# A change to a kernel

A Trainium2 kernel in Tile. Each change is traced through the code before it is run; then its result is given, and at the end why.

## The inputs

From the reference program:

~~~python
D_MODEL = 1024
BATCH = 1
SEQ = 256
DEPTH = 1
D_MIX = D_MODEL
C_CONV = D_MIX // 4
C_POOL = D_MIX // 4
C_ATTN = D_MIX - C_CONV - C_POOL
DIFF_HEADS = 4
DIFF_HEAD_DIM = C_ATTN // (2 * DIFF_HEADS)
CONV_WIDTH = 31
POOL_WINDOWS = (2, 4, 8, 16)
POOL_GROUP = C_POOL // len(POOL_WINDOWS)
N_IN = 2 * C_CONV + C_POOL + 3 * C_ATTN
N_EXPERT_GROUPS = 4
EXPERTS_PER_GROUP = 4
N_EXPERTS = N_EXPERT_GROUPS * EXPERTS_PER_GROUP
D_EXPERT = D_MODEL // 4
MOE_TOP_K = 2
ATTN_BLOCK = 128
NORM_EPS = 1e-6
DEPTH_2 = 2
HEAD_DIM = 64
A_Q_HEADS = 8
A_KV_HEADS = 2
WINDOW = 128
B_HEADS = 8
WIN_ROWS = 8
WIN_COLS = 16
QCOLS = 16
KCOLS = QCOLS + WIN_COLS
C_Q_HEADS = 8
C_KV_HEADS = 2
A_Q = A_Q_HEADS * HEAD_DIM
A_KV = A_KV_HEADS * HEAD_DIM
B_W = B_HEADS * HEAD_DIM
C_Q = C_Q_HEADS * HEAD_DIM
C_KV = C_KV_HEADS * HEAD_DIM
BRANCH_WIDTH = A_Q
N_BRANCH = 3
IN_SIZES = (A_Q, A_KV, A_KV, B_W, B_W, B_W, C_Q, C_KV, C_KV, N_BRANCH * D_MODEL)
D_FF = 2816
META = 16
BLOCK = 128
def setup_inputs(seed=0):
    out = dict(first_inputs(seed))
    for name, value in second_inputs(seed + 1).items():
        if name != "x":
            out[name + "_2"] = value
    return out
def setup_inputs(seed=0):
    import zlib
    import numpy as np
    out = dict(_drawn_inputs(seed))
    spreads = {}
    factors = {'conv_b': 3.695,
     'conv_ln_g': 4.726,
     'conv_ln_b': 7.047,
     'conv_pw_b': 3.74,
     'pool_scale': 3.844,
     'q_norm_g': 4.844,
     'k_norm_g': 4.341,
     'router_g_b': 8.0,
     'router_e_b': 8.0,
     'ffn1_norm_2': 6.122,
     'mix_norm_2': 8.0,
     'sink_a_2': 8.0,
     'rpb_b_2': 6.469,
     'qnorm_c_2': 8.0,
     'knorm_c_2': 8.0,
     'ffn2_norm_2': 6.295,
     'final_norm_2': 2.726}
    for name, (base, spread) in spreads.items():
        noise = np.random.default_rng([zlib.crc32(name.encode()), seed]).standard_normal(out[name].shape)
        drawn = base * np.exp(spread * noise) if base else spread * noise
        out[name] = __import__('jax').numpy.asarray(drawn.astype(out[name].dtype))
    for name, factor in factors.items():
        out[name] = (out[name] * factor).astype(out[name].dtype)
    return out
~~~

## The kernel

This version passes the check below. Parts that the changes do not touch are left out, as marked.

~~~python
from contextlib import ExitStack
import numpy as np
import concourse.bass as bass
from concourse import mybir
F32 = mybir.dt.float32
F32R = mybir.dt.float32r
I32 = mybir.dt.int32
AF = mybir.ActivationFunctionType
ALU = mybir.AluOpType
AX = mybir.AxisListType
PSUM = bass.MemoryType.PSUM
D = 1024
KC = 8
S = 256
META = 16
T = S + META
# ... lines 17 to 22 left out
HD = 64
RSQRT_MAGIC = float(0x5F3759DF)
LAM_INIT = 0.8 - 0.6 * float(np.exp(0.0))
# ... lines 26 to 28 left out
def order(ms, kc, first):
    out = [(k, m) for k in range(kc) for m in ms[:first]]
    for m in ms[first:]:
        out += [(k, m) for k in range(kc)]
    return out
FFN_IN_MS = [m for c in range(FC) for m in (c, FC + c)]
Z_MS = (
    [("ka", 0), ("qa", 0), ("va", 0), ("qa", 1), ("qa", 2), ("qa", 3)]
    + [(n, i) for i in range(4) for n in ("kb", "qb", "vb")]
    + [("g", m) for m in range(4)]
    + [("kc", 0), ("qc", 0), ("qc", 1), ("qc", 2), ("qc", 3), ("vc", 0)]
    + [("g", m) for m in range(4, 24)]
# ... lines 41 to 46 stand in the diff
        out += [("in", e)] if e < 16 else []
        out += [("down", e - 1)] if e else []
    return out
def z_columns():
    pair = lambda o, i: np.concatenate([np.arange(o + 64 * h, o + 64 * h + 64) for h in (i, i + 4)])
    run = lambda o, i: np.arange(o + 128 * i, o + 128 * i + 128)
    qa, ka, va, qb, kb, vb, qc, kc, vc, g = np.cumsum([0, 512, 128, 128, 512, 512, 512, 512, 128, 128])
    out = []
    for n, i in Z_MS:
        if n in ("qa", "qc"):
            out.append(pair(qa if n == "qa" else qc, i))
        else:
# ... lines 59 to 65 stand in the diff
    return out
def section_starts():
    out, t = {}, 0
    for n, c in sections():
# ... lines 70 to 73 left out
def cut(w, plan, rows=None, cols=None):
    kc, nm = w.shape[0] // 128, w.shape[1] // 128
    t = w.reshape(kc, 128, nm, 128).transpose(0, 2, 1, 3)
    return t[[k for k, m in plan], [m for k, m in plan]]
def lay_stream(i):
    st = section_starts()
    n_units = -(-st["end"] // UNIT)
    out = np.zeros((n_units, 128, UNIT, 128), np.float32)
    def put(name, tiles):
        t0, o = st[name], 0
        while o < len(tiles):
            u, s = divmod(t0 + o, UNIT)
            n = min(UNIT - s, len(tiles) - o)
            out[u, :, s:s + n] = tiles[o:o + n].transpose(1, 0, 2)
            o += n
    w1 = i["w_in"][0]
    plan = order(range(14), KC, 4)
    put("w1a", cut(w1, [(k, W1_COL[m]) for k, m in plan]))
    put("w1v", cut(w1, [(k, m) for k in range(KC) for m in range(14, 18)]))
    put("pw", cut(i["conv_pw_w"][0], order(range(2), 2, 0)))
    pool = np.zeros((2, 128, 128), np.float32)
    for g in range(4):
# ... lines 96 to 102 stand in the diff
            w = np.concatenate([i["w_gate"][0, e], i["w_up"][0, e]], 1)
            parts.append(cut(w, [(k, m) for k in range(KC) for m in range(4)]))
        else:
            parts.append(cut(i["w_down"][0, e], [(f, m) for f in range(2) for m in range(8)]))
    put("moe", np.concatenate(parts))
    cols = np.concatenate(z_columns())
    hp = np.concatenate([np.arange(64 * h, 64 * h + 64) for c in range(4) for h in (c, c + 4)])
    for l in range(2):
        for f in (1, 2):
            put(f"f{f}i{l}", cut(i[f"ffn{f}_w_in_2"][l], order(FFN_IN_MS, KC, 4)))
            put(f"f{f}o{l}", cut(i[f"ffn{f}_w_out_2"][l], order(range(8), FC, 0)))
        put(f"z{l}", cut(i["w_in_2"][l][:, cols], order(range(len(Z_MS)), KC, 4)))
# ... lines 115 to 125 left out
def lay_params(i):
    parts, at = [], 0
    def add(name, a):
        nonlocal at
        PARAMS[name] = (at, a.shape[1])
        parts.append(a)
        at += a.shape[1]
# ... lines 133 to 149 left out
    lam = np.zeros((128, 4), np.float32)
# ... lines 151 to 166 left out
def shared_tables():
    out = {}
    def add(name, a):
        out[name] = np.asarray(a)
# ... lines 171 to 204 left out
    half = np.zeros((128, 2))
# ... lines 206 to 212 left out
    sel = np.zeros((10, 5, 128))
# ... lines 214 to 218 left out
def block1_tables():
# ... lines 220 to 222 left out
        for qc in range(2):
# ... lines 224 to 229 left out
    sel = np.zeros((16, 8, 128))
    for c in range(8):
        for r in range(2):
            sel[2 * c + r, c, 64 * r:64 * r + 64] = 1
    out["sel"] = sel.reshape(16, 1024)
    return out
def moe_tables():
    return {
        "down": np.broadcast_to(np.arange(N_GROUPS, 0, -1)[None], (128, N_GROUPS)),
# ... lines 239 to 245 stand in the diff
    for _name, _a in _set.items():
        TABLES[_name] = (_at, _a.shape[1])
        _at += _a.shape[1]
def lay_tables(which):
    out = np.zeros((128, sum(a.shape[1] for a in TABLE_SETS[which].values())), np.float32)
    for name, a in TABLE_SETS[which].items():
        o, n = TABLES[name]
        out[:a.shape[0], o:o + n] = a
    return out
class Stream:
    def __init__(self, nc, src, first, last, wraw, wh, wl, depth, ahead):
        self.nc, self.src, self.depth, self.ahead = nc, src, depth, ahead
        self.wraw, self.wh, self.wl = wraw, wh, wl
# ... lines 259 to 261 left out
        self.raw, self.parts = {}, {}
    def load_to(self, n):
        while self.loaded < n and self.loaded * UNIT < self.last:
            t = self.wraw.tile([128, UNIT * 128], F32, name="raw")
            self.nc.sync.dma_start(t, self.src[self.loaded])
            self.raw[self.loaded] = t
            self.loaded += 1
# ... lines 269 to 296 left out
class Weave:
    def __init__(self):
        self.now, self.due = 0, []
    def after(self, ticks, fn):
        self.due.append((self.now + ticks, fn))
# ... lines 302 to 309 left out
    def run(self, fill, events, first, last):
        done = 0
        for _ in fill:
            self.tick()
            if self.now >= first:
                want = len(events) * (self.now + 1 - first) / (last - first)
                while done < min(len(events), int(want)) and events[done]():
                    done += 1
        while done < len(events) or self.due:
            if done < len(events) and events[done]():
                done += 1
            self.tick()
class Kernel:
    def __init__(self, ctx, tc, a):
# ... lines 324 to 326 left out
        self.const = pool("const", 1)
        self.act = pool("act", 1)
        self.tmp = pool("tmp", 2)
        self.tiny = pool("tiny", 4)
        self.mm = pool("mm", 4, space=PSUM)
        self.ps = pool("ps", 1, space=PSUM)
        self.starts = section_starts()
        self.stream = Stream(self.nc, a["stream"], 0, self.starts["end"], pool("wraw", 4), pool("wh", 9), pool("wl", 8), 4, 6)
# ... lines 335 to 347 stand in the diff
            nc.vector.tensor_scalar(self.nsink[:, 9 * l + 8:9 * l + 9], self.param(f"sinkm{l}"), -1.0, None, op0=ALU.mult)
    def weight(self, t):
        h, l = self.stream.chunk(t // CHUNK)
        s = slice(t % CHUNK * 128, t % CHUNK * 128 + 128)
        return h[:, s], l[:, s]
    def weight4(self, t):
        return self.stream.chunk(t // CHUNK)
    def mm_w(self, out, xh, xl, wh, wl, start, stop):
        mm = self.nc.tensor.matmul
        mm(out, xl, wh, start=start, stop=False)
        mm(out, xh, wh, start=False, stop=False)
        mm(out, xh, wl, start=False, stop=stop)
    def mm3(self, out, t, xh, xl, start, stop):
        h, l = self.weight(t)
        mm = self.nc.tensor.matmul
# ... lines 363 to 375 stand in the diff
            seen[m] += 1
            if seen[m] == kc:
                evac(m, acc.pop(m))
                if not every:
                    yield m
            if every and (i + 1) % every == 0:
# ... lines 382 to 388 stand in the diff
    def rsqrt(self, src, shape, mul, name):
        v = self.nc.vector
        a = self.tiny.tile(shape, F32, name=name + "a", tag="rs_a")
        y = self.tiny.tile(shape, F32, name=name + "y", tag="rs_y")
        h = self.tiny.tile(shape, F32, name=name + "h", tag="rs_h")
        t = self.tiny.tile(shape, F32, name=name + "t", tag="rs_t")
        v.tensor_scalar(a, src, mul, EPS, op0=ALU.mult, op1=ALU.add)
        v.tensor_scalar(y.bitcast(I32), a.bitcast(I32), -0.5, RSQRT_MAGIC, op0=ALU.mult, op1=ALU.add)
        v.tensor_scalar(h, a, -0.5, None, op0=ALU.mult)
        for _ in range(3):
            v.tensor_mul(t, y, y)
            v.tensor_mul(t, t, h)
            v.scalar_tensor_tensor(y, t, 1.5, y, op0=ALU.add, op1=ALU.mult)
        return y
    def norm_chunk(self, k, n, gain):
# ... lines 404 to 406 left out
        xh, xl = self.cur
# ... lines 408 to 412 left out
    def square_chunk(self, k, n):
        nc = self.nc
        x = self.X[:, k, :n]
        if k == 0:
            self.sq = self.tmp.tile([128, T], F32, name="sqacc", bufs=1)[:, :n]
# ... lines 418 to 427 left out
            nc.tensor.matmul(p[:, j:j + 1], self.sq[:, c:c + 128], self.table("ones")[:, :1], start=True, stop=True)
        w = len(cuts)
        return self.rsqrt(p[:, :w], [128, w], 1.0 / D, "nr")
    def spread(self, y, n):
        nc = self.nc
        dg = self.tmp.tile([128, T], F32, name="dg", tag="sq1")
        ident = self.table("ident")
        for j in range(2):
            nc.vector.tensor_scalar(dg[:, 128 * j:128 * j + 128], ident, y[:, j:j + 1], None, op0=ALU.mult)
        if n > S:
            nc.vector.tensor_scalar(dg[:, S:T], ident[:, 112:128], y[:, 2:3], None, op0=ALU.mult)
        b = self.ps.tile([128, 512], F32, name="pb", tag="t", bufs=2)[:, :n]
        nc.tensor.matmul(b, self.table("ones"), dg[:, :n], start=True, stop=True)
        return b
    def norm_rows(self, n):
        self.rtok = self.norm_tok(n)
# ... lines 444 to 446 left out
    def new_parts(self):
        self.cur = tuple(self.act.tile([128, KC, T], F32R, name=n) for n in ("xh", "xl"))
    def ffn(self, f, l, n, gain, n_next):
        nc = self.nc
        xh, xl = self.cur
# ... lines 452 to 455 left out
        def evac(m, p):
# ... lines 457 to 459 left out
                g = self.tmp.tile([128, T], F32, name="t2")[:, :n]
# ... lines 461 to 470 left out
        for _ in self.linear(f"f{f}i{l}", order(FFN_IN_MS, KC, 4), KC, lambda k: xh[:, k, :n], lambda k: xl[:, k, :n], n, evac):
# ... lines 472 to 479 left out
        for _ in self.linear(f"f{f}o{l}", order(range(8), FC, 0), FC, lambda k: ah[:, k, :n], lambda k: al[:, k, :n], n, evac2):
            pass
    def block2(self, first=False):
        nc = self.nc
        with ExitStack() as ctx:
# ... lines 485 to 492 left out
            for l in range(2):
                n = T if l == 0 else S
                self.ffn(1, l, T, f"mix_norm{l}", T)
                Mixer(self, l, n, *self.cur).run(lambda k: self.norm_chunk(k, n, f"ffn2_norm{l}"))
                self.ffn(2, l, n, "ffn1_norm1" if l == 0 else None, n)
            rb = self.norm_rows(S)
            out = self.act.tile([128, KC, S], F32, name="out", tag="xh")
            for k in range(KC):
                nc.vector.scalar_tensor_tensor(out[:, k], self.X[:, k, :S], self.param("final_norm", k), rb,
# ... lines 502 to 504 left out
class Block1:
    def __init__(self, K):
        self.K, self.nc = K, K.nc
    def run(self):
# ... lines 509 to 519 stand in the diff
        return self.p1.tile(shape, dt, name=name)
# ... lines 521 to 541 stand in the diff
        nc.tensor.matmul(p[:, :2], K.table("ones"), self.prod, start=True, stop=True)
        e = self.one([128, 2], "lam_e")
        nc.scalar.activation(e, p[:, :2], AF.Exp)
        self.nlam = self.one([128, 1], "nlam")
        nc.vector.scalar_tensor_tensor(self.nlam, e[:, 1:2], -LAM_INIT, e[:, 0:1], op0=ALU.add, op1=ALU.subtract)
# ... lines 547 to 555 stand in the diff
        self.cv = [self.one([128, S], f"cv{c}") for c in range(2)]
# ... lines 557 to 572 stand in the diff
            h, l = K.weight4(t + 4 * k)
# ... lines 574 to 584 stand in the diff
        kind, i = W1_KIND[m]
        if kind == "a":
            self.av[i] = z = K.tmp.tile([128, T], F32, name="t3")[:, :S]
            nc.vector.scalar_tensor_tensor(z, p, 0.5, rb, op0=ALU.mult, op1=ALU.mult)
        elif kind == "ag":
# ... lines 590 to 596 stand in the diff
            nc.vector.tensor_mul(z[:, 16:], p, rb)
            self.pool_mix(i, z)
# ... lines 599 to 628 stand in the diff
        d = K.tmp.tile([128, T], F32, name="t4")[:, :S]
        cur, w = z, 1
        sums = []
        while w < (4 if c == 0 else 16):
            nxt = self.p2.tile([128, 16 + S], F32, name=f"win{w}", bufs=1)
            g.memset(nxt[:, :16], 0.0)
            g.tensor_add(nxt[:, 16:], cur[:, 16:], cur[:, 16 - w:16 + S - w])
            cur, w = nxt, 2 * w
            sums.append(nxt)
        inv = self.table("count")[:, S * c:S * c + S]
# ... lines 639 to 642 left out
        self.two(("pool", c), d)
    def two(self, key, x):
        K, nc = self.K, self.nc
        h = self.one([128, S], f"{key[0]}{key[1]}h", F32R)
        l = self.one([128, S], f"{key[0]}{key[1]}l", F32R)
        nc.scalar.activation(h, x, AF.Copy)
        nc.vector.tensor_sub(l, x, h.bitcast(F32))
        self.qk[key] = h, l
    def conv_steps(self):
        K, nc = self.K, self.nc
        for j in range(31):
            for c in range(2):
                y, u = self.cv[c], self.u[c][:, j:j + S]
                w = K.param("conv_w", 31 * c + j)
                if j == 0:
                    nc.vector.tensor_scalar(y, u, w, K.param("conv_b", c), op0=ALU.mult, op1=ALU.add)
                else:
                    nc.vector.scalar_tensor_tensor(y, u, w, y, op0=ALU.mult, op1=ALU.add)
# ... lines 661 to 688 stand in the diff
        nc.scalar.activation(h, p, AF.Identity, scale=scale, bias=bias)
        if isinstance(bias, float):
# ... lines 691 to 749 stand in the diff
        mx = K.tiny.tile([128, 2], F32, name="m")
        sm = K.tiny.tile([128, 2], F32, name="s")
        for m in range(2):
            nc.vector.tensor_tensor_reduce(out=P[:, m, :w], in0=sc[:, m, :w], in1=self.table(f"alibi{h}{qc}"), scale=-1.0,
# ... lines 754 to 759 stand in the diff
        nc.vector.tensor_scalar(P[:, 0, :w], P[:, 0, :w], r[:, 0:1], None, op0=ALU.mult)
        nc.vector.scalar_tensor_tensor(P[:, 0, :w], P[:, 1, :w], r[:, 1:2], P[:, 0, :w], op0=ALU.mult, op1=ALU.add)
        self.st[qc, h] = P
    def turn(self, qc, h):
        K, nc = self.K, self.nc
        P = self.st[qc, h]
        p = K.ps.tile([128, 512], F32, name="pt", tag="t", bufs=2)
        w = 128 * (qc + 1)
        for c in range(qc + 1):
            nc.tensor.transpose(p[:, 128 * c:128 * c + 128], P[:, 0, 128 * c:128 * c + 128], K.table("ident"))
        t = self.p2.tile([128, S], F32, name="PT1")
        nc.scalar.activation(t[:, :w], p[:, :w], AF.Copy)
        self.st[qc, h] = t
    def pv(self, qc, h):
        K, nc = self.K, self.nc
        t = self.st[qc, h]
        p = K.ps.tile([128, 512], F32, name="po", tag="t", bufs=2)
        for c in range(qc + 1):
            nc.tensor.matmul(p[:, :128], t[:, 128 * c:128 * c + 128], self.v[:, c, 128 * h:128 * h + 128], start=c == 0, stop=c == qc)
        if h == 0:
            self.osb = self.p2.tile([128, 4, 128], F32, name="osb")
            self.oss = self.p2.tile([128, 4], F32, name="oss")
        nc.vector.tensor_copy(self.osb[:, h], p[:, :128])
        j = K.tmp.tile([128, T], F32, name="t2")
        nc.scalar.activation(j[:, :128], p[:, :128], AF.Square, accum_out=self.oss[:, h:h + 1])
# ... lines 785 to 794 stand in the diff
        if k == 0:
            self.xg = self.pm.tile([128, KC, S], F32, name="xg")
        nc.vector.tensor_scalar(self.xg[:, k], K.X[:, k, :S], K.param("ffn_norm_g", k), None, op0=ALU.mult)
        K.square_chunk(k, S)
    def moe(self):
        K, nc = self.K, self.nc
        ident = K.table("ident")
        r = K.norm_tok(S)
        self.hh = self.one([128, 2, D], "hh", F32R)
        self.hlo = self.one([128, 2, D], "hlo", F32R)
        lg = K.ps.tile([128, 512], F32, name="lg", tag="t", bufs=2)
        for j in range(2):
            for k in range(KC):
                nc.tensor.matmul(lg[:, 20 * j:20 * j + 20], self.xg[:, k, 128 * j:128 * j + 128], self.rw[:, k], start=k == 0, stop=k == KC - 1)
        logits = self.one([128, 2, 20], "logits")
# ... lines 810 to 813 left out
                p = K.mm.tile([128, 512], F32, name="acc")
# ... lines 815 to 821 left out
        self.experts(after=lambda k: K.norm_chunk(k, T, "ffn1_norm0"))
    def first_max(self, x, w, name):
        K, nc = self.K, self.nc
# ... lines 825 to 840 left out
    def route(self, logits):
        K, nc = self.K, self.nc
# ... lines 843 to 858 left out
        tmp = t("tmp", [128, 2, 4])
# ... lines 860 to 879 left out
        o2, p2 = self.first_max(rest, 4, "e2")
# ... lines 881 to 889 left out
        v.tensor_tensor(o2, o2, bc(p2, 4), op=ALU.mult)
        v.tensor_add(self.gates, self.gates, o2)
        p = K.ps.tile([128, 512], F32, name="rk", tag="t", bufs=2)
        nc.tensor.matmul(p[:, 0:4], self.table("before"), self.oh[:, 0], start=True, stop=True)
        nc.tensor.matmul(p[:, 4:8], self.table("before"), self.oh[:, 1], start=True, stop=False)
        nc.tensor.matmul(p[:, 4:8], K.table("ones"), self.oh[:, 0], start=False, stop=True)
        for j in range(2):
            nc.tensor.matmul(p[:, 8:12], K.table("ones"), self.oh[:, j], start=j == 0, stop=j == 1)
# ... lines 898 to 905 left out
        K, nc = self.K, self.nc
# ... lines 907 to 918 left out
                p = K.mm.tile([128, 512], F32, name="acc")
# ... lines 920 to 928 left out
        p = K.ps.tile([128, 512], F32, name="pt", tag="t", bufs=2)
        for j in range(2):
            nc.tensor.transpose(p[:, 128 * j:128 * j + 128], ohf[:, j], K.table("ident"))
# ... lines 932 to 938 left out
    def gate_up(self, e, src, t):
        K, nc = self.K, self.nc
        (xh, xl), _, gw = src
        acc = K.mm.tile([128, 512], F32, name="acc")
# ... lines 943 to 950 left out
        K, nc = self.K, self.nc
        p = K.ps.tile([128, 512], F32, name="pt", tag="t", bufs=2)
        for f in range(2):
            nc.tensor.transpose(p[:, 128 * f:128 * f + 128], s[:, 128 * f:128 * f + 128], K.table("ident"))
# ... lines 955 to 960 left out
        K = self.K
# ... lines 962 to 968 left out
        K, nc = self.K, self.nc
# ... lines 970 to 986 left out
    def experts(self, base=0, after=lambda k: None):
        K = self.K
# ... lines 989 to 992 left out
        for e in range(17):
# ... lines 994 to 996 left out
            if pend is not None:
                pe, at, psrc = pend
                if pe % 4 == 0:
                    acc = K.ps.tile([128, 2, 512], F32, name="sc")
# ... lines 1001 to 1018 left out
        K, nc = self.K, self.nc
# ... lines 1020 to 1028 left out
class Mixer:
    def __init__(self, K, l, n, xh, xl):
        self.K, self.nc, self.l, self.n, self.xh, self.xl = K, K.nc, l, n, xh, xl
        self.final = set()
        self.z, self.bias, self.mp, self.mpm = {}, {}, {}, {}
    def run(self, after):
        K, nc, l, n = self.K, self.nc, self.l, self.n
        self.gates = K.big.tile([128, 24, T], F32, name="gates", tag="bigA")
        ob = K.big.tile([128, 24, T], F32R, name="ob", tag="bigB")
        self.oh, self.ol = ob[:, :12], ob[:, 12:]
        self.rb = K.norm_rows(T)
        self.ssq = None
        self.weave = Weave()
        self.after = self.weave.after
        first = 14 if n == T else 10
        self.weave.run(self.fillers(), self.events(), first, 2 * len(Z_MS) + 8)
        self.finish(after)
    def fillers(self):
        K = self.K
        width = lambda m: self.n if Z_MS[m][0] in ("qa", "qb", "qc", "g") else T
        yield from K.linear(f"z{self.l}", order(range(len(Z_MS)), KC, 4), KC, lambda k: self.xh[:, k], lambda k: self.xl[:, k],
                            width, self.evac, every=4)
        for b in range(2):
            yield from self.up(b)
    def evac(self, m, p):
        K, nc = self.K, self.nc
        kind, i = Z_MS[m]
# ... lines 1056 to 1062 left out
        if kind in ("qb", "kb"):
            z = K.kvb.tile([128, T], F32, name="z" + kind)
        elif kind in ("va", "vb", "vc"):
# ... lines 1066 to 1069 left out
        if kind in ("qa", "qb"):
# ... lines 1071 to 1074 left out
        if kind in ("qa", "ka"):
# ... lines 1076 to 1079 left out
        elif kind in ("vb", "va", "vc"):
            self.values(kind, i, z)
        elif kind in ("qb", "kb"):
            self.final.add((kind, i))
        else:
            s = K.tmp.tile([128, T], F32, name="t2")[:, :w]
# ... lines 1086 to 1088 left out
        K, nc = self.K, self.nc
# ... lines 1090 to 1103 left out
    def values(self, kind, i, z):
        K, nc = self.K, self.nc
# ... lines 1106 to 1110 left out
        ident = K.table("ident")
# ... lines 1112 to 1116 left out
            p = K.ps.tile([128, 512], F32, name="pv", tag="t", bufs=2)
# ... lines 1118 to 1120 left out
        def meta():
            p = K.ps.tile([128, 512], F32, name="pw", tag="t", bufs=2)
# ... lines 1123 to 1126 left out
    def head_squares(self, kind, i, s):
        K, nc = self.K, self.nc
        w = s.shape[1]
        if self.ssq is None:
            self.ssq = K.tiny.tile([128, 3, 10], F32, name="ssq")
# ... lines 1132 to 1134 left out
        p = K.ps.tile([128, 512], F32, name="ph", tag="t", bufs=2)
        cuts = [0, 128] if w == S else [0, 128, T - 128]
        for j, o in enumerate(cuts):
            nc.tensor.matmul(p[:, 2 * j:2 * j + 2], s[:, o:o + 128], K.table("half"), start=True, stop=True)
# ... lines 1139 to 1142 left out
    def norm_c(self):
        K, nc = self.K, self.nc
        y = K.rsqrt(self.ssq, [128, 3, 10], 1.0 / HD, "rc")
        yt = K.tmp.tile([10, T], F32, name="yt", bufs=1)
        def turn():
            p = K.ps.tile([128, 512], F32, name="pt", tag="t", bufs=2)
            for j in range(3):
                nc.tensor.transpose(p[:10, 128 * j:128 * j + 128], y[:, j], K.table("ident"))
            nc.scalar.activation(yt[:, :S], p[:10, :S], AF.Copy)
            nc.scalar.activation(yt[:, S:T], p[:10, S + 128 - META:S + 128], AF.Copy)
        def one(c):
            key = ("kc", 0) if c == 4 else ("qc", c)
            z = self.z[key]
            self.final.add(key)
            w = z.shape[1]
            self.rope(z, "C", "knorm" if c == 4 else "qnorm")
            b = K.ps.tile([128, 512], F32, name="pb", tag="t", bufs=2)[:, :w]
            nc.tensor.matmul(b, K.table("selC")[:10, 128 * c:128 * c + 128], yt[:, :w], start=True, stop=True)
            nc.vector.scalar_tensor_tensor(z, z, 1.0 if c == 4 else HD ** -0.5, b, op0=ALU.mult, op1=ALU.mult)
# ... lines 1162 to 1164 left out
    def events(self):
        self.pt = {}
        pairs = [(b, i) for b in range(3) for i in range(4)]
        out = []
        def step(f, *a):
            def event():
                if f == self.scores and not all(k in self.final for k in self.needs(*a)):
                    return False
                f(*a)
                return True
            out.append(event)
        order = []
# ... lines 1177 to 1199 left out
    def needs(self, b, i, qc):
        n = "abc"[b]
        ks = [("q" + n, j) for j in (range(4) if qc == 2 else [i])]
# ... lines 1203 to 1209 left out
    def softmax(self, sc, P, Pm, heads, keys=slice(0, T)):
        K, nc = self.K, self.nc
# ... lines 1212 to 1229 left out
        K, nc = self.K, self.nc
# ... lines 1231 to 1239 left out
        for h, _, _ in heads:
# ... lines 1241 to 1243 left out
    def scores(self, b, i, qc):
        K, nc, l = self.K, self.nc, self.l
        sc = K.ps.tile([128, 2, 512], F32, name="sc")
        P = K.soft.tile([128, 2, T], F32, name="P", bufs=3)
        Pm = K.soft.tile([128, 2, META], F32, name="Pm", bufs=4)
        nxt = self.next_unit.get((b, i, qc))
        if nxt and nxt[0] == 1 and nxt[2] < 2:
            self.bias[nxt] = K.soft.tile([128, 2, T], F32, name="bias")
            nc.sync.dma_start(self.bias[nxt], K.a["rpb"][l, nxt[1], nxt[2]])
        self.pt[b, i, qc] = P, Pm
        if qc == 2:
            qd = K.tmp.tile([128, 4, 32], F32, name="qd", bufs=1)
            nc.gpsimd.memset(qd, 0.0)
            for c in range(4):
                q, k, _ = self.qkv(b, c)
# ... lines 1259 to 1261 left out
            for c in range(4):
                q, k, _ = self.qkv(b, c)
# ... lines 1264 to 1269 left out
        q, k, _ = self.qkv(b, i)
# ... lines 1271 to 1275 left out
        elif b == 1:
            bias = self.bias[b, i, qc]
# ... lines 1278 to 1282 left out
        K, nc = self.K, self.nc
        ident = K.table("ident")
        P, _ = self.pt[b, i, qc]
        p = K.ps.tile([128, 512], F32, name="pt", tag="t", bufs=2)
# ... lines 1287 to 1294 left out
            p = K.ps.tile([128, 512], F32, name="pt", tag="t", bufs=2)
# ... lines 1296 to 1301 left out
        big, small = self.turned
# ... lines 1303 to 1306 left out
        self.pt[b, i] = big, small
    def turn_meta(self, b, i):
        K, nc = self.K, self.nc
        big, small = self.pt[b, i]
        p = K.ps.tile([128, 512], F32, name="pt", tag="t", bufs=2)
        for c in range(2):
            nc.tensor.transpose(p[:32, 128 * c:128 * c + 128], self.pt[b, i, c][1].rearrange("p h k -> p (h k)"), K.table("ident"))
# ... lines 1314 to 1317 left out
    def pv(self, b, i):
        K, nc, n = self.K, self.nc, self.n
        big, small = self.pt[b, i]
        v, vm = self.qkv(b, i)[2]
        o = K.ps.tile([128, 512], F32, name="po", tag="t", bufs=2)[:, :n]
        nc.tensor.matmul(o, vm, small[:, :n], start=True, stop=False)
        for c in range(2):
            for h in range(2):
                nc.tensor.matmul(o[64 * h:64 * h + 64], v[:, c, 64 * h:64 * h + 64], big[:, c, h, :n], start=False, stop=c == 1)
        j = 4 * b + i
        nc.scalar.activation(self.oh[:, j, :n], o, AF.Copy)
        nc.vector.tensor_sub(self.ol[:, j, :n], o, self.oh[:, j, :n].bitcast(F32))
    def up(self, b):
        K, nc, n = self.K, self.nc, self.n
# ... lines 1332 to 1348 left out
    def finish(self, after):
        K, nc, n = self.K, self.nc, self.n
        for _ in self.up(2):
            pass
        def evac(m, p):
            x = K.X[:, m, :n]
            nc.vector.scalar_tensor_tensor(x, p, 0.5, x, op0=ALU.mult, op1=ALU.add)
            after(m)
        for _ in K.linear(f"wo{self.l}", order(range(8), KC, 4), KC, lambda k: self.oh[:, k, :n],
                          lambda k: self.ol[:, k, :n], n, evac):
            pass
# ... lines 1360 to 1373 left out
        K = Kernel(ctx, tc, a)
# ... lines 1375 to 1391 left out
~~~

## The check

Each version is built for the chip and then run in the instruction-level simulator with its race detector on. The run must end, and the outputs must be finite and agree with the reference within bounds. A version can fail by a data race, a semaphore race, a deadlock, NaN or inf, wrong values, a read of memory that it has not written, or a refusal by the build. The simulator fills memory that was never written with NaN and refuses most reads of bytes that still belong to an earlier tile. Tile gives a tile its slot at its first write; tiles of one tag take their slots in the order in which the code first writes them, while other ready work may be reordered; a deadlock over slots is found when the kernel is built.

## Change 1, to the kernel above

~~~diff
--- before.py
+++ after.py
@@ -41,6 +41,7 @@
 )
 W1_KIND = ([("a", 0), ("ag", 0), ("a", 1), ("ag", 1)] + [(n, i) for i in range(4) for n in "qk"] + [("p", 0), ("p", 1)])
 W1_COL = [{"a": 0, "ag": 2, "p": 4, "q": 6, "k": 10}[n] + i for n, i in W1_KIND]
+W1_OUT = (2, 3, 4, 5, 6, 7, 0, 1)
 def moe_order():
     out = []
     for e in range(17):
@@ -59,7 +60,7 @@
             out.append(run({"ka": ka, "va": va, "qb": qb, "kb": kb, "vb": vb, "kc": kc, "vc": vc, "g": g}[n], i))
     return out
 def sections():
-    out = [("w1a", 14 * KC), ("w1v", 4 * KC), ("pw", 4), ("pool", 2), ("pad", 2), ("w1o", 64), ("moe", 16 * 48)]
+    out = [("w1a", 14 * KC), ("w1v", 4 * KC), ("pool", 2), ("pad", 2), ("w1o0", 8), ("pw", 4), ("w1o1", 56), ("moe", 16 * 48)]
     for l in range(2):
         out += [(f"f1i{l}", 2 * FC * KC), (f"f1o{l}", FC * KC), (f"z{l}", len(Z_MS) * KC), (f"br{l}", 96),
                 (f"wo{l}", 64), (f"f2i{l}", 2 * FC * KC), (f"f2o{l}", FC * KC)]
@@ -96,7 +97,9 @@
         o = 64 * (g % 2)
         pool[g // 2, o:o + 64, o:o + 64] = i["pool_w"][0, g]
     put("pool", pool)
-    put("w1o", cut(i["w_out"][0], order(range(4), KC, 4) + order(range(4, 8), KC, 4)))
+    out1 = cut(i["w_out"][0], [(k, 4 * g + m) for g in range(2) for k in W1_OUT for m in range(4)])
+    put("w1o0", out1[:8])
+    put("w1o1", out1[8:])
     parts = []
     for kind, e in moe_order():
         if kind == "in":
@@ -239,7 +242,10 @@
         "before": np.arange(128)[:, None] < np.arange(128)[None],
         "iota": np.broadcast_to(np.arange(128)[None], (128, 128)),
     }
-TABLE_SETS = {"tables": shared_tables(), "tables1": block1_tables(), "tablesm": moe_tables()}
+_all = shared_tables()
+_core = ("ident", "ones", "half")
+TABLE_SETS = {"core": {n: _all[n] for n in _core}, "tables": {n: a for n, a in _all.items() if n not in _core},
+              "tables1": block1_tables(), "tablesm": moe_tables()}
 TABLES = {}
 for _set in TABLE_SETS.values():
     _at = 0
@@ -335,13 +341,15 @@
     def setup(self):
         nc, a = self.nc, self.a
         self.tab = self.const.tile([128, a["tables"].shape[1]], F32, name="tab")
+        self.core = self.const.tile([128, a["core"].shape[1]], F32, name="core")
         self.par = self.const.tile([128, a["params"].shape[1]], F32, name="par")
         self.X = self.const.tile([128, KC, T], F32, name="X")
         self.nsink = self.const.tile([128, 18], F32, name="nsink")
         nc.sync.dma_start(self.par, a["params"])
-        nc.sync.dma_start(self.X[:, :, :S], a["x"])
-        nc.sync.dma_start(self.X[:, :, S:], a["meta"])
-        nc.scalar.dma_start(self.tab, a["tables"])
+        for k in range(0, KC, 2):
+            nc.sync.dma_start(self.X[:, k:k + 2, :S], a["x"][:, k:k + 2])
+        self.stream.load_to(1)
+        nc.sync.dma_start(self.core, a["core"])
         self.stream.load_to(4)
         for l in range(2):
             nc.vector.tensor_scalar(self.nsink[:, 9 * l:9 * l + 8], self.param(f"sink{l}", 0, 8), -1.0, None, op0=ALU.mult)
@@ -363,13 +371,14 @@
         mm(out, h, xl, start=start, stop=False)
         mm(out, h, xh, start=False, stop=False)
         mm(out, l, xh, start=False, stop=stop)
-    def linear(self, name, plan, kc, xh, xl, n, evac, at=0, every=0):
+    def linear(self, name, plan, kc, xh, xl, n, evac, at=0, every=0, bank=None):
         t = self.starts[name] + at
+        bank = bank or (lambda: self.mm.tile([128, T], F32, name="acc"))
         acc, seen = {}, {}
         for i, (k, m) in enumerate(plan):
             w = n(m) if callable(n) else n
             if m not in acc:
-                acc[m] = self.mm.tile([128, T], F32, name="acc")[:, :w]
+                acc[m] = bank()[:, :w]
                 seen[m] = 0
             self.mm3(acc[m], t, xh(k)[:, :w], xl(k)[:, :w], seen[m] == 0, seen[m] == kc - 1)
             t += 1
@@ -382,7 +391,7 @@
                 yield m
     def table(self, name):
         o, n = TABLES[name]
-        return self.tab[:, o:o + n]
+        return (self.core if name in TABLE_SETS["core"] else self.tab)[:, o:o + n]
     def param(self, name, j=0, n=1):
         o, _ = PARAMS[name]
         return self.par[:, o + j:o + j + n]
@@ -509,11 +518,12 @@
         K = self.K
         with K.tc.tile_pool(name="mo", bufs=1) as self.pm:
             with K.tc.tile_pool(name="b1", bufs=1) as self.p1, K.tc.tile_pool(name="b1d", bufs=2) as self.p2:
-                self.small()
+                self.weave = Weave()
+                self.after = self.weave.after
                 for k in range(KC):
                     K.norm_chunk(k, S, "attn_norm_g")
-                self.project()
-                self.attend()
+                self.small()
+                self.mixers()
             with K.tc.tile_pool(name="m1", bufs=1) as self.p1, K.tc.tile_pool(name="m2", bufs=2) as self.p2:
                 self.moe()
     def one(self, shape, name, dt=F32):
@@ -521,21 +531,25 @@
     def small(self):
         K, nc, a = self.K, self.nc, self.K.a
         self.tab = self.one([128, a["tables1"].shape[1]], "tab1")
-        nc.scalar.dma_start(self.tab, a["tables1"])
         self.rw = self.pm.tile([128, KC, 20], F32, name="rw")
         self.rbias = self.pm.tile([128, 20], F32, name="rbias")
         self.tabm = self.pm.tile([128, a["tablesm"].shape[1]], F32, name="tabm")
-        nc.scalar.dma_start(self.tabm, a["tablesm"])
-        nc.scalar.dma_start(self.rw, a["router_w"])
-        nc.scalar.dma_start(self.rbias, a["router_b"])
         prod = self.one([128, 2], "prod")
         for j in range(2):
-            nc.vector.tensor_mul(prod[:, j:j + 1], K.param("lambda", 2 * j), K.param("lambda", 2 * j + 1))
+            nc.gpsimd.tensor_mul(prod[:, j:j + 1], K.param("lambda", 2 * j), K.param("lambda", 2 * j + 1))
         self.prod = prod
         self.qg = self.one([128, 1], "qg")
-        nc.vector.tensor_scalar(self.qg, K.param("q_norm_g"), HD ** -0.5, None, op0=ALU.mult)
+        nc.gpsimd.tensor_scalar(self.qg, K.param("q_norm_g"), HD ** -0.5, None, op0=ALU.mult)
         self.sg = self.one([128, 1], "sg")
-        nc.vector.tensor_scalar(self.sg, K.param("attn_sub_norm_g"), 1.0 - LAM_INIT, None, op0=ALU.mult)
+        nc.gpsimd.tensor_scalar(self.sg, K.param("attn_sub_norm_g"), 1.0 - LAM_INIT, None, op0=ALU.mult)
+    def more_tables(self):
+        K, nc, a = self.K, self.nc, self.K.a
+        nc.sync.dma_start(self.tab, a["tables1"])
+        nc.sync.dma_start(self.tabm, a["tablesm"])
+        nc.sync.dma_start(self.rw, a["router_w"])
+        nc.sync.dma_start(self.rbias, a["router_b"])
+        nc.sync.dma_start(K.X[:, :, S:], a["meta"])
+        nc.sync.dma_start(K.tab, a["tables"])
     def lam(self):
         K, nc = self.K, self.nc
         p = K.ps.tile([128, 512], F32, name="pl", tag="t", bufs=2)
@@ -547,9 +561,8 @@
     def table(self, name):
         o, n = TABLES[name]
         return (self.tabm if name in TABLE_SETS["tablesm"] else self.tab)[:, o:o + n]
-    def project(self):
-        K, nc = self.K, self.nc
-        xh, xl = K.cur
+    def mixers(self):
+        K, nc = self.K, self.nc
         self.rb = K.norm_rows(S)
         self.rtok = K.rtok
         self.u = [self.one([128, 30 + S], f"u{c}") for c in range(2)]
@@ -557,16 +570,22 @@
         for c in range(2):
             nc.gpsimd.memset(self.u[c][:, :30], 0.0)
         self.mix = self.p1.tile([128, 2, KC, S], F32R, name="mix")
-        self.qk = {}
-        self.av = {}
+        self.qk, self.av, self.st = {}, {}, {}
+        self.final = set()
         self.ssq = self.one([128, 2, 16], "ssq1")
+        self.after(4, self.more_tables)
+        self.after(6, self.lam)
+        self.weave.run(self.fillers(), self.events(), 24, 48)
+        self.finish()
+    def fillers(self):
+        K = self.K
+        xh, xl = K.cur
+        plan = order(range(len(W1_KIND)), KC, 4)
         conv = self.conv_steps()
-        self.lam()
-        plan = order(range(len(W1_KIND)), KC, 4)
-        for m in K.linear("w1a", plan, KC, lambda k: xh[:, k, :S], lambda k: xl[:, k, :S], S, self.evac):
-            if m >= 3:
-                for _ in range(7):
-                    next(conv, None)
+        for i, _ in enumerate(K.linear("w1a", plan, KC, lambda k: xh[:, k], lambda k: xl[:, k], S, self.evac, every=4)):
+            yield
+            for _ in range(2 if i >= 8 else 0):
+                next(conv, None)
         acc = [K.mm.tile([128, 512], F32, name="acc") for _ in range(2)]
         t = K.starts["w1v"]
         for k in range(KC):
@@ -574,11 +593,47 @@
             for j in range(2):
                 s = slice(128 * j, 128 * j + 128)
                 K.mm_w(acc[j], xh[:, k, s], xl[:, k, s], h, l, k == 0, k == KC - 1)
+            yield
+            for _ in range(3):
+                next(conv, None)
         self.v = self.one([128, 2, 512], "v")
         for j in range(2):
-            nc.scalar.activation(self.v[:, j], acc[j], AF.Copy, scale=self.rtok[:, j:j + 1])
+            self.nc.scalar.activation(self.v[:, j], acc[j], AF.Copy, scale=self.rtok[:, j:j + 1])
+        self.final.add("v")
         for _ in conv:
             pass
+        self.after(3, lambda: None)
+        self.conv_norm()
+        for c in range(2):
+            h, l = self.qk["pool", c]
+            evac = lambda m, p: self.mixed(2 + c, p, scale=K.param("pool_scale", c))
+            yield from K.linear("pool", [(0, 0)], 1, lambda k: h, lambda k: l, S, evac, at=c)
+        yield from self.out_tiles(0, (2, 3))
+        while ("conv", 1) not in self.qk:
+            yield
+        yield
+        evac = lambda m, p: self.mixed(m, p, bias=K.param("conv_pw_b", m))
+        yield from K.linear("pw", order(range(2), 2, 0), 2, lambda k: self.qk["conv", k][0], lambda k: self.qk["conv", k][1], S, evac,
+                            bank=lambda: K.ps.tile([128, 512], F32, name="pc", tag="t", bufs=2))
+    def out_tiles(self, g, ks):
+        K = self.K
+        if ks[0] == W1_OUT[0]:
+            self.acc = [K.mm.tile([128, T], F32, name="acc")[:, :S] for _ in range(4)]
+        for k in ks:
+            j = 32 * g + 4 * W1_OUT.index(k)
+            t = K.starts["w1o0"] + j if j < 8 else K.starts["w1o1"] + j - 8
+            for m in range(4):
+                K.mm3(self.acc[m], t + m, self.mix[:, 0, k], self.mix[:, 1, k], k == W1_OUT[0], k == W1_OUT[-1])
+            yield k
+    def finish(self):
+        K, nc = self.K, self.nc
+        for g in range(2):
+            for _ in self.out_tiles(g, W1_OUT[2:] if g == 0 else W1_OUT):
+                pass
+            for m in range(4):
+                x = K.X[:, 4 * g + m, :S]
+                nc.vector.tensor_add(x, x, self.acc[m])
+                self.moe_chunk(4 * g + m)
     def evac(self, m, p):
         K, nc = self.K, self.nc
         rb = self.rb
@@ -590,7 +645,8 @@
             z = K.tmp.tile([128, T], F32, name="t1")[:, :S]
             nc.vector.tensor_mul(z, p, rb)
             nc.scalar.activation(z, z, AF.Tanh, scale=0.5)
-            nc.vector.scalar_tensor_tensor(self.u[i][:, 30:], z, 1.0, self.av.pop(i), op0=ALU.add, op1=ALU.mult)
+            a = self.av.pop(i)
+            self.after(1, lambda: nc.vector.scalar_tensor_tensor(self.u[i][:, 30:], z, 1.0, a, op0=ALU.add, op1=ALU.mult))
         elif kind == "p":
             z = self.p2.tile([128, 16 + S], F32, name="pin")
             nc.gpsimd.memset(z[:, :16], 0.0)
@@ -599,30 +655,39 @@
         else:
             z = self.one([128, S], f"z{kind}{i}")
             nc.vector.tensor_mul(z, p, rb)
-            c = 2 * i + (kind == "k")
+            self.qk[kind, i] = z
             s = K.tmp.tile([128, T], F32, name="t2")[:, :S]
             nc.scalar.activation(s, z, AF.Square)
-            q = K.ps.tile([128, 512], F32, name="ph", tag="t", bufs=2)
+            self.after(2, lambda: self.head_squares(kind, i, s))
+    def head_squares(self, kind, i, s):
+        K, nc = self.K, self.nc
+        c = 2 * i + (kind == "k")
+        q = K.ps.tile([128, 512], F32, name="ph", tag="t", bufs=2)
+        for j in range(2):
+            nc.tensor.matmul(q[:, 2 * j:2 * j + 2], s[:, 128 * j:128 * j + 128], K.table("half"), start=True, stop=True)
+        nc.vector.tensor_copy(self.ssq[:, :, 2 * c:2 * c + 2], q[:, :4].rearrange("p (j r) -> p j r", r=2))
+        if (kind, i) == ("k", 3):
+            self.norm_qk()
+    def norm_qk(self):
+        K, nc = self.K, self.nc
+        y = K.rsqrt(self.ssq, [128, 2, 16], 1.0 / HD, "rq")
+        yt = self.one([16, S], "yt1")
+        def turn():
+            p = K.ps.tile([128, 512], F32, name="pt", tag="t", bufs=2)
             for j in range(2):
-                nc.tensor.matmul(q[:, 2 * j:2 * j + 2], s[:, 128 * j:128 * j + 128], K.table("half"), start=True, stop=True)
-            nc.vector.tensor_copy(self.ssq[:, :, 2 * c:2 * c + 2], q[:, :4].rearrange("p (j r) -> p j r", r=2))
-            self.qk[kind, i] = z
-            if (kind, i) == ("k", 3):
-                self.norm_qk()
-    def norm_qk(self):
-        K, nc = self.K, self.nc
-        y = K.rsqrt(self.ssq, [128, 2, 16], 1.0 / HD, "rq")
-        p = K.ps.tile([128, 512], F32, name="pt", tag="t", bufs=2)
-        for j in range(2):
-            nc.tensor.transpose(p[:16, 128 * j:128 * j + 128], y[:, j], K.table("ident"))
-        yt = self.one([16, S], "yt1")
-        nc.scalar.activation(yt, p[:16, :S], AF.Copy)
-        for c in range(8):
-            i, kind = c // 2, "qk"[c % 2]
-            z = self.qk[kind, i]
-            b = K.ps.tile([128, 512], F32, name="pb", tag="t", bufs=2)[:, :S]
-            nc.tensor.matmul(b, self.table("sel")[:16, 128 * c:128 * c + 128], yt, start=True, stop=True)
-            nc.vector.scalar_tensor_tensor(z, z, self.qg if kind == "q" else K.param("k_norm_g"), b, op0=ALU.mult, op1=ALU.mult)
+                nc.tensor.transpose(p[:16, 128 * j:128 * j + 128], y[:, j], K.table("ident"))
+            nc.scalar.activation(yt, p[:16, :S], AF.Copy)
+        def one(i):
+            for kind in "qk":
+                c = 2 * i + (kind == "k")
+                z = self.qk[kind, i]
+                b = K.ps.tile([128, 512], F32, name="pb", tag="t", bufs=2)[:, :S]
+                nc.tensor.matmul(b, self.table("sel")[:16, 128 * c:128 * c + 128], yt, start=True, stop=True)
+                nc.vector.scalar_tensor_tensor(z, z, self.qg if kind == "q" else K.param("k_norm_g"), b, op0=ALU.mult, op1=ALU.mult)
+            self.final.add(i)
+        self.after(2, turn)
+        for i in range(4):
+            self.after(4 + i, lambda i=i: one(i))
     def pool_mix(self, c, z):
         K, nc = self.K, self.nc
         g = nc.gpsimd
@@ -661,28 +726,32 @@
                 yield
     def conv_norm(self):
         K, nc = self.K, self.nc
-        p = K.ps.tile([128, 512], F32, name="pm", tag="t", bufs=2)[:, :S]
-        for c in range(2):
-            nc.tensor.matmul(p, K.table("ones"), self.cv[c], start=c == 0, stop=c == 1)
-        yield
         sq = []
-        for c in range(2):
-            nc.vector.scalar_tensor_tensor(self.cv[c], p, -1.0 / 256, self.cv[c], op0=ALU.mult, op1=ALU.add)
-            s = K.tmp.tile([128, T], F32, name="t2")[:, :S]
-            nc.scalar.activation(s, self.cv[c], AF.Square)
-            sq.append(s)
-        p = K.ps.tile([128, 512], F32, name="pq", tag="t", bufs=2)
-        for j in range(2):
+        def mean():
+            p = K.ps.tile([128, 512], F32, name="pm", tag="t", bufs=2)[:, :S]
             for c in range(2):
-                nc.tensor.matmul(p[:, j:j + 1], sq[c][:, 128 * j:128 * j + 128], K.table("ones")[:, :1], start=c == 0, stop=c == 1)
-        y = K.rsqrt(p[:, :2], [128, 2], 1.0 / 256, "rl")
-        yield
-        b = K.spread(y, S)
-        for c in range(2):
-            nc.vector.scalar_tensor_tensor(self.cv[c], self.cv[c], K.param("conv_ln_g", c), b, op0=ALU.mult, op1=ALU.mult)
-            nc.scalar.activation(self.cv[c], self.cv[c], AF.Silu, bias=K.param("conv_ln_b", c))
-            self.two(("conv", c), self.cv[c])
-        yield
+                nc.tensor.matmul(p, K.table("ones"), self.cv[c], start=c == 0, stop=c == 1)
+            for c in range(2):
+                nc.vector.scalar_tensor_tensor(self.cv[c], p, -1.0 / 256, self.cv[c], op0=ALU.mult, op1=ALU.add)
+                s = K.tmp.tile([128, T], F32, name="t2")[:, :S]
+                nc.scalar.activation(s, self.cv[c], AF.Square)
+                sq.append(s)
+        def var():
+            p = K.ps.tile([128, 512], F32, name="pq", tag="t", bufs=2)
+            for j in range(2):
+                for c in range(2):
+                    nc.tensor.matmul(p[:, j:j + 1], sq[c][:, 128 * j:128 * j + 128], K.table("ones")[:, :1], start=c == 0, stop=c == 1)
+            y = K.rsqrt(p[:, :2], [128, 2], 1.0 / 256, "rl")
+            self.after(2, lambda: scale(y))
+        def scale(y):
+            b = K.spread(y, S)
+            for c in range(2):
+                nc.vector.scalar_tensor_tensor(self.cv[c], self.cv[c], K.param("conv_ln_g", c), b, op0=ALU.mult, op1=ALU.mult)
+                nc.scalar.activation(self.cv[c], self.cv[c], AF.Silu, bias=K.param("conv_ln_b", c))
+            for c in range(2):
+                self.two(("conv", c), self.cv[c])
+        self.after(1, mean)
+        self.after(2, var)
     def mixed(self, m, p, cols=slice(0, S), scale=1.0, bias=0.0):
         K, nc = self.K, self.nc
         h, l = self.mix[:, 0, m, cols], self.mix[:, 1, m, cols]
@@ -691,59 +760,30 @@
             nc.vector.scalar_tensor_tensor(l, p, scale, h.bitcast(F32), op0=ALU.mult, op1=ALU.subtract)
         else:
             nc.vector.scalar_tensor_tensor(l, p, bias, h.bitcast(F32), op0=ALU.add, op1=ALU.subtract)
-    def pointwise(self):
-        K = self.K
-        evac = lambda m, p: self.mixed(m, p, bias=K.param("conv_pw_b", m))
-        yield from K.linear("pw", order(range(2), 2, 0), 2, lambda k: self.qk["conv", k][0], lambda k: self.qk["conv", k][1], S, evac)
-        for c in range(2):
-            h, l = self.qk["pool", c]
-            evac = lambda m, p: self.mixed(2 + c, p, scale=K.param("pool_scale", c))
-            yield from K.linear("pool", [(0, 0)], 1, lambda k: h, lambda k: l, S, evac, at=c)
-    def attend(self):
+    def events(self):
         units = [(qc, h) for qc in range(2) for h in range(4)]
-        fill = self.fillers()
-        self.st = {}
-        n = len(units)
-        for s in range(n + 2):
-            if s < n:
-                self.scores(*units[s])
-            if 0 <= s - 1 < n:
-                self.turn(*units[s - 1])
-            if 0 <= s - 2 < n:
-                self.pv(*units[s - 2])
-            next(fill, None)
-        for _ in fill:
-            pass
-        self.finish()
-    def fillers(self):
-        yield from self.conv_norm()
-        yield from self.pointwise()
-        yield from self.out_tiles(0, 0, 4)
-    def out_tiles(self, g, k0, k1):
-        K = self.K
-        if k0 == 0:
-            self.acc = [K.mm.tile([128, T], F32, name="acc")[:, :S] for _ in range(4)]
-        t = K.starts["w1o"] + 32 * g + 4 * k0
-        for k in range(k0, k1):
-            for m in range(4):
-                K.mm3(self.acc[m], t, self.mix[:, 0, k], self.mix[:, 1, k], k == 0, k == KC - 1)
-                t += 1
-            yield k
-    def finish(self):
-        K, nc = self.K, self.nc
-        for g in range(2):
-            for _ in self.out_tiles(g, 4 if g == 0 else 0, KC):
-                pass
-            for m in range(4):
-                x = K.X[:, 4 * g + m, :S]
-                nc.vector.tensor_add(x, x, self.acc[m])
-                self.moe_chunk(4 * g + m)
+        out = []
+        def step(f, *a):
+            def event():
+                if f == self.scores and a[1] not in self.final or f == self.pv and "v" not in self.final:
+                    return False
+                f(*a)
+                return True
+            out.append(event)
+        for s in range(len(units) + 3):
+            if s < len(units):
+                step(self.scores, *units[s])
+            if 0 <= s - 2 < len(units):
+                step(self.turn, *units[s - 2])
+            if 0 <= s - 3 < len(units):
+                step(self.pv, *units[s - 3])
+        return out
     def scores(self, qc, h):
         K, nc = self.K, self.nc
         w = 128 * (qc + 1)
         q, k = self.qk["q", h], self.qk["k", h]
         sc = K.ps.tile([128, 2, 512], F32, name="sc")
-        P = self.p2.tile([128, 2, S], F32, name="P1")
+        P = self.p2.tile([128, 2, S], F32, name="P1", bufs=3)
         for m in range(2):
             p = slice(64 * m, 64 * m + 64)
             nc.tensor.matmul(sc[:, m, :w], q[p, 128 * qc:128 * qc + 128], k[p, :w], start=True, stop=True)
@@ -754,6 +794,9 @@
                                            scalar=BIG, op0=ALU.add, op1=ALU.min, accum_out=mx[:, m:m + 1])
         for m in range(2):
             nc.scalar.activation(P[:, m, :w], P[:, m, :w], AF.Exp, scale=-1.0, bias=mx[:, m:m + 1], accum_out=sm[:, m:m + 1])
+        self.after(1, lambda: self.combine(qc, h, P, sm, w))
+    def combine(self, qc, h, P, sm, w):
+        K, nc = self.K, self.nc
         r = K.tiny.tile([128, 2], F32, name="r")
         nc.vector.reciprocal(r, sm)
         nc.vector.tensor_mul(r[:, 1:2], r[:, 1:2], self.nlam)
@@ -785,10 +828,15 @@
         if h < 3:
             return
         y = K.rsqrt(self.oss, [128, 4], 1.0 / 128, "ro")
+        osb = self.osb
+        for h in range(4):
+            nc.vector.tensor_scalar(osb[:, h], osb[:, h], y[:, h:h + 1], None, op0=ALU.mult)
+        self.after(2, lambda: self.turn_back(qc, osb))
+    def turn_back(self, qc, osb):
+        K, nc = self.K, self.nc
         p = K.ps.tile([128, 512], F32, name="pt", tag="t", bufs=2)
         for h in range(4):
-            nc.vector.tensor_scalar(self.osb[:, h], self.osb[:, h], y[:, h:h + 1], None, op0=ALU.mult)
-            nc.tensor.transpose(p[:, 128 * h:128 * h + 128], self.osb[:, h], K.table("ident"))
+            nc.tensor.transpose(p[:, 128 * h:128 * h + 128], osb[:, h], K.table("ident"))
         self.mixed(slice(4, 8), p.rearrange("p (h q) -> p h q", h=4), cols=slice(128 * qc, 128 * qc + 128), scale=self.sg)
     def moe_chunk(self, k):
         K, nc = self.K, self.nc
~~~

### Trace

1. Hunks in order. W1_OUT and the sections reorder the w_out stream: pool, pad, w1o0 (8), pw, w1o1 (56). `lay_stream` cuts `out1` to match. The tables split into `core` and `tables`. `setup` loads X in four DMAs, then one stream unit, then `core`; `meta` and the other tables move to `more_tables`. `linear` gains `bank`. `small` moves its arithmetic to gpsimd. `mixers` runs a Weave with (24, 48). `fillers`, `out_tiles` and `finish` are rewritten. Parts of `evac`, `norm_qk` and `conv_norm`, and all of `head_squares`, `combine` and `turn_back`, become delayed calls; the tags to watch are the PSUM tag "t" (2 slots), "sc", `acc` (4 slots) and SBUF tag `t2` (2 slots). `P1` gets 3 slots.

2. Stream indices. w1a is 0..111, w1v 112..143, pool 144, pad 146, w1o0 148..155, pw 156..159, w1o1 160..215, moe 216. The old moe start was 112+32+4+2+2+64 = 216, the same. `out_tiles(0, (2, 3))` has j=0 and 4, tiles 148..155. For k=4, j=8 gives w1o1+0. For g=1, k=1, j=60 and m=3 give w1o1+55, the last tile. `out1` is listed as (g, k in W1_OUT, m), index 32g+4·idx+m, so content agrees. Use is ascending: pool, w1o0, pw, w1o1.

3. Do `start` and `stop` follow the new order? Start is k==2 and stop is k==1; group 0 takes 2,3 in the fillers and 4,5,6,7,0,1 in `finish`. The four `acc` banks stay open meanwhile, so pw must not use `mm`; `bank=lambda: K.ps.tile(... tag="t", bufs=2)` sends it elsewhere. With first=0 the plan finishes m=0, evacuates it, then starts m=1. Separate banks keep the zero regions apart.

4. Tables. `ident`, `ones` and `half` come from `core`, loaded in `setup`. `sel`, `count` and `alibi` are read from tick 29 or from the pool evacuations (ticks 25 on), after `more_tables` at tick 4. `lam` at tick 6 reads `ones` and `prod`, both written. `nlam` is first read in `combine`, after tick 29. The gpsimd operations read SBUF only. The added `P1` slot is 2 KiB per partition; the total cannot be formed.

5. Tick numbers. The `tick` body is left out; `after` stores `self.now + ticks`, and `run` calls `tick()` and then tests `events`. Taken as advancing `now` and calling what is due, `after(1)` fires in the next tick. w1a has 112 entries and `every=4`, so 28 yields. The first four outputs take 32 entries, 8 yields; every later one takes 2. k3 is plan output 11, done at entry 96, evacuated with now=23. `head_squares` is due at 25, `turn` at 27, `one(i)` at 29+i. w1v takes ticks 29..36. With now=36, `v` is made final, the convolution drains and `conv_norm` registers `mean` for 37 and `var` for 38.

6. Events. There are 24; want = 24·(now+1-24)/24 = now-23. The list is s00, s01, s02, t00, s03, t01, p00, s10, t02, p01, s11, t03, p02, s12, t10, p03, and so on. At 29: s00. At 30: s01. At 31: s02, t00. At 32: s03, t01. Event 6, p00, then returns False through `"v" not in self.final` until v is final. At 36 done is still 6. `final.add("v")` comes before the next yield, so tick 37 is the first where p00 can run, with want = 14. Eight events run at once: p00, s10, t02, p01, s11, t03, p02, s12.

7. Does the burst exhaust `P1` or `sm`? P02 and P03 are live, P10 takes the third slot; t02 frees P02 for P11, t03 frees P03 for P12. Their `combine` calls are due at 38, before t10. `sm` has three live of 4 slots. Neither blocks.

8. Does the burst meet `conv_norm` in `t2`? In tick 37 `mean` runs first: for each c it writes `s = K.tmp.tile([128, T], F32, name="t2")`. Pool `tmp` has 2 slots, and `sq.append(s)` keeps both for `var`, which reads them at tick 38: `nc.tensor.matmul(p[:, j:j + 1], sq[c]...`. The events of tick 37 are traced in between, and each pv does `j = K.tmp.tile([128, T], F32, name="t2")` with an ACT Square writing it. Are these one tag? No tag is given, and `name="out", tag="xh"` in `block2` joins tiles made with `name=n`, so the name serves as tag. So j00 must wait for sq0 to be released, and j01 and j02 queue after it.

9. Could `var` simply be scheduled early? Its matmuls depend on no pv, so a single pv would be rescued. But `var` writes `pq`, tag "t" with 2 slots, and "t" tiles take slots in code order: pm, po00, pt02, po01, pt03, po02, pq. pm is freed by mean's vector operations. po00 is read by `tensor_copy` and by `nc.scalar.activation(j[:, :128], p[:, :128], AF.Square, ...)`; it is held until j00 runs. pt02 takes the other slot and leaves once copied to PT1 (t00's PT1 is free after p00's matmul). po01 takes that slot and is held until j01 runs. Both "t" slots are now held, and pt03, po02 and pq wait.

10. The cycle: j00 waits for sq0; sq0 waits for var's matmuls into pq; pq waits for a "t" slot; the slots belong to po00 and po01; these wait for j00 and j01. Nothing outside the ring releases any of them. The evacuations of po00 cannot go elsewhere, since the Square is its own reader.

11. How firm is the order of step 8? If `tick` called due work before advancing `now`, `mean` would land at 38, after the burst, with only t10 before `var`, and the cycle would vanish. The hidden lines decide that; the usual form, with `after(1)` meaning the next tick, gives the cycle.

12. Remaining places. `head_squares` of q0 runs two ticks after its evacuation, before k0's `t2` write, so two slots suffice there. The `ag` lambda keeps its own z, a and i. `turn_back` takes `osb` by argument. `pw` waits for `("conv", 1) not in self.qk`. None of these adds a fault.

13. Weighing. Stream order, table loads and accumulation flags hold. The one fault found is the slot ring between `t2` and "t" in tick 37, caused by pv events held back for `v` and released together with `mean`. It involves no timing, only code order, so the build's scheduling should be where it stops. The forecast is a deadlock found at build, with the unseen `tick` body as the remaining doubt.

Verdict before the run: it deadlocks (chance of passing: 14 in 100).

### Result

The version deadlocked.

~~~text
DeadlockException: Deadlock detected!
Tile raw_1249 (needed by I-1250, InstDMACopy from kernel.py::272) is waiting for a slot of tag 'raw' (without tag= or offset=, a tile's tag is its name) of pool 'wraw' (bufs=4); all of that tag's slots are held by raw_1022, raw_1080, raw_1108, raw_948.
Tile po_1160 (needed by I-1161, InstMatmult from kernel.py::821) is waiting for a slot of tag 't' of pool 'ps' (bufs=2); all of that tag's slots are held by po_1139, pt_1156.
Tile t2_1144 (needed by I-1145, InstActivation from kernel.py::827) is waiting for a slot of tag 't2' (without tag= or offset=, a tile's tag is its name) of pool 'tmp' (bufs=2); all of that tag's slots are held by t2_1134, t2_1137.
If the tiles on a line above must be live at the same time, raise bufs= for their tag or give some of them another tag.
  line 1435, in kernel: with tile.TileContext(nc) as tc:
~~~

## Trying a fix

Steps 8 and 10 found it: t2_1134 and t2_1137 are the squares kept for `var`, and t2_1144 is the first pv's `j`. po_1139 waits on that Square; pt_1156 and po_1160 follow. The squares need slots that pv does not use.

~~~diff
--- before.py
+++ after.py
@@ -734,5 +734,5 @@
             for c in range(2):
                 nc.vector.scalar_tensor_tensor(self.cv[c], p, -1.0 / 256, self.cv[c], op0=ALU.mult, op1=ALU.add)
-                s = K.tmp.tile([128, T], F32, name="t2")[:, :S]
+                s = K.tmp.tile([128, T], F32, name="t3")[:, :S]
                 nc.scalar.activation(s, self.cv[c], AF.Square)
                 sq.append(s)
~~~

The two squares take the `t3` slots that the `a` projections used; their readers, the delayed writes of `self.u`, come before `mean`. The pv Squares then find `t2` free, so `po` banks can be released and `pq` follows. The tag and its shape already exist, so no space is added. Left-out users of `t3`, and wrong values or a race that the deadlock hid, remain the doubt. Chance of passing: 80 in 100.

The patched version passed the check.

The run confirms that moving the squares to `t3` ends the deadlock and that no race or wrong value hid behind it; the patched version was not run on a chip. The patch cures the fault. It adds a wait of the squares for the last reads of the two `a` tiles, which were due long before, and gives up no part of the change. The forecast's doubt about left-out users of `t3` did not bear out.

## Why change 1 failed

The check's rule decides: tiles of one tag are first written in code order, so a write cannot pass an earlier one that waits for a slot. A tile held across delayed calls then deadlocks if that write finds no slot of its tag left and the reader of the held tile needs that write done first, directly or through a slot freed only behind it, as `pq` does here. The slot counts come from the code.

Before change 1 the squares also used `t2`, but `conv_norm` wrote them and issued their reading matmuls between the same two yields, so no pv was traced in between.

On a chip. The build stops while the instructions are being ordered, so no program exists and nothing reaches a chip.

The trace in hindsight. The forecast was right, and step 8 decided it: the two squares hold `t2` while pv's Square queues. Two steps misname a holder of tag "t". Step 9 has "leaves once copied to PT1" and "po01 takes that slot"; step 10 has "the slots belong to po00 and po01". In the message the second slot is still held by `pt_1156`, and `po_1160` waits; likely the copy out of `pt_1156` stands behind the blocked Square on ScalarE. The ring through the first Square stands. Recounted and correct: stream starts 144 to 216, k3 at entry 96, v after tick 36, eight events at 37. Steps 5 and 11 rested on the left-out `tick`; the ids, 1134 and 1137 before 1139, settle that `mean` came before the pv.

To carry over. When a block is split into delayed calls, list each tile held from one call to the next, and check whether work released between them writes the same tag with no slot of it left, while the reader that frees the tile needs a slot behind that work.
